# A change to a kernel

A Trainium2 kernel in raw Bass. Each change is traced through the code before it is run; then its result is given, and at the end why.

## The inputs

From the reference program:

~~~python
D_MODEL = 1024
BATCH = 1
SEQ = 256
DEPTH = 1
DEC_BATCH = 1
DEC_SEQ = 512
PAST_LEN = 128
MIX_WIDTH = D_MODEL
HG_HEADS = 4
HG_KEY_DIM = 128
HG_VAL_DIM = (MIX_WIDTH // 2) // HG_HEADS
HG_FWIDTH = HG_HEADS * HG_KEY_DIM
HG_WIDTH = HG_HEADS * HG_VAL_DIM
HG_CHUNK = 64
DA_HEADS = 4
DA_QK_DIM = 64
DA_VAL_DIM = 2 * DA_QK_DIM
DA_QK_WIDTH = DA_HEADS * 2 * DA_QK_DIM
DA_WIDTH = DA_HEADS * DA_VAL_DIM
ROT_DIM = DA_QK_DIM // 4
ROPE_THETA = 500000.0
Q_BLOCK = 128
N_EXPERTS = 16
CAPACITY_FACTOR = 2
D_FF = 2816
NORM_EPS = 1e-6
IN_WIDTHS = (HG_FWIDTH, HG_FWIDTH, HG_FWIDTH, HG_WIDTH, HG_WIDTH, DA_QK_WIDTH, DA_QK_WIDTH, DA_WIDTH)
IN_WIDTH = HG_FWIDTH * 3 + HG_WIDTH * 2 + DA_QK_WIDTH * 2 + DA_WIDTH
kernel_name = "hymba_hgrn2_diffattn_ec_moe_encoder"
_drawn_inputs = setup_inputs
def setup_inputs(seed: int = 0) -> dict:
    key = jax.random.key(seed)
    ks = jax.random.split(key, 20)
    def nrm(k, shape, scale):
        return jax.random.normal(k, shape, jnp.float32) * scale
    def gain(k, shape):
        return 1.0 + 0.02 * jax.random.normal(k, shape, jnp.float32)
    return {
        "x_prompt": nrm(ks[0], (BATCH, SEQ, D_MODEL), 1.0),
        "x_sample": nrm(ks[1], (DEC_BATCH, DEC_SEQ, D_MODEL), 1.0),
        "norm1_w": gain(ks[2], (DEPTH, D_MODEL)),
        "w_in": nrm(ks[3], (DEPTH, D_MODEL, IN_WIDTH), D_MODEL ** -0.5),
        "hg_lb_fwd": nrm(ks[4], (DEPTH + 1, HG_FWIDTH), 0.1),
        "hg_lb_bwd": nrm(ks[5], (DEPTH + 1, HG_FWIDTH), 0.1),
        "hg_norm_w": gain(ks[6], (DEPTH, HG_VAL_DIM)),
        "q_norm_w": gain(ks[7], (DEPTH, DA_QK_DIM)),
        "k_norm_w": gain(ks[8], (DEPTH, DA_QK_DIM)),
        "lambda_q1": nrm(ks[9], (DEPTH, DA_QK_DIM), 0.1),
        "lambda_k1": nrm(ks[10], (DEPTH, DA_QK_DIM), 0.1),
        "lambda_q2": nrm(ks[11], (DEPTH, DA_QK_DIM), 0.1),
        "lambda_k2": nrm(ks[12], (DEPTH, DA_QK_DIM), 0.1),
        "subln_w": gain(ks[13], (DEPTH, DA_VAL_DIM)),
        "w_out": nrm(ks[14], (DEPTH, MIX_WIDTH, D_MODEL), MIX_WIDTH ** -0.5),
        "norm2_w": gain(ks[15], (DEPTH, D_MODEL)),
        "router_w": nrm(ks[16], (DEPTH, D_MODEL, N_EXPERTS), D_MODEL ** -0.5),
        "w1": nrm(ks[17], (DEPTH, N_EXPERTS, D_MODEL, D_FF), D_MODEL ** -0.5),
        "w3": nrm(ks[18], (DEPTH, N_EXPERTS, D_MODEL, D_FF), D_MODEL ** -0.5),
        "w2": nrm(ks[19], (DEPTH, N_EXPERTS, D_FF, D_MODEL), D_FF ** -0.5),
    }
def setup_inputs(seed=0):
    import zlib
    import numpy as np
    out = dict(_drawn_inputs(seed))
    spreads = {}
    factors = {'hg_lb_fwd': 8.0,
     'hg_lb_bwd': 8.0,
     'hg_norm_w': 4.407,
     'q_norm_w': 3.783,
     'k_norm_w': 4.399,
     'lambda_q1': 5.688,
     'lambda_k1': 8.0,
     'subln_w': 3.867,
     'norm2_w': 4.108,
     'lambda_q2': 7.163,
     'lambda_k2': 8.0}
    for name, (base, spread) in spreads.items():
        noise = np.random.default_rng([zlib.crc32(name.encode()), seed]).standard_normal(out[name].shape)
        drawn = base * np.exp(spread * noise) if base else spread * noise
        out[name] = __import__('jax').numpy.asarray(drawn.astype(out[name].dtype))
    for name, factor in factors.items():
        out[name] = (out[name] * factor).astype(out[name].dtype)
    return out
~~~

## The kernel

This version passes the check below. Parts that the changes do not touch are left out, as marked.

~~~python
from contextlib import ExitStack
import numpy as np
import concourse.bass as bass
from concourse import mybir
F32 = mybir.dt.float32
F32R = mybir.dt.float32r
U32 = mybir.dt.uint32
U8 = mybir.dt.uint8
ALU = mybir.AluOpType
ACT = mybir.ActivationFunctionType
AX = mybir.AxisListType
P = 128
D = 1024
KT = D // P
PROMPT, SAMPLE = 256, 512
T = PROMPT + SAMPLE
TILES = T // P
PROMPT_TILES = PROMPT // P
FIRST_TILE = [0, 0, 2, 2, 2, 2]
KEY_TILES = [2, 2, 4, 4, 4, 4]
HEADS = 4
HW = HEADS * P
EPS = 1e-6
QK_DIM = 64
LAM_INIT = 0.2
HC = 256
PIECES = 8 * HW // HC
FM_PIECES = 3 * HW // HC
FM_UNITS = 3 * HEADS
TM_UNITS = (PIECES - FM_PIECES) * TILES
LEVELS = [64, 32, 16, 8, 4, 2, 1]
NL = len(LEVELS)
PER_HEAD = 1 + NL
LUS = HEADS * PER_HEAD
LAG = 3
LU_AT = [LAG + i * (TM_UNITS - LAG) // LUS for i in range(LUS)]
STAGES = 4
STATE_UNITS = [(0, 0), (1, 1), (0, 2), (1, 5), (0, 3), (1, 4), (0, 4), (1, 3)]
ATT_UNITS = TILES * HEADS
WO_AT = TILES + 1
NORM_AT = ATT_UNITS
PROBS = 3
EXPERTS = 16
FF = 2816
FT = FF // P
CAP_P, CAP_S = 2 * PROMPT // EXPERTS, 2 * SAMPLE // EXPERTS
SLOTS = CAP_P + CAP_S
FC = 352
NFC = FF // FC
W2_KT = [3, 3, 3, 3, 3, 3, 2, 2]
W2_AT = [sum(W2_KT[:j]) for j in range(len(W2_KT))]
CHUNKS = 2 * NFC + len(W2_KT)
RING = 6
SPLIT = 3
EARLY = 2
CHUNK = 3 * D
TILES_AFTER = [FC * (c + 1) // P for c in range(NFC)]
T_PER_EXPERT = NFC + 2
def build(nc, x, norm1, w_in, lbf, lbb, hgw, qw, kw, lams, subw, w_out, norm2, rw, w1, w3, w2,
          ident_d, masks_d, cos_d, sin_d, out, tm_d, xt_d):
    perm = ExitStack()
    def sb(stack, name, shape, dt=F32, side="left"):
        return stack.enter_context(nc.sbuf_tensor(name, shape, dt, side=side))
    def sem(name):
        return perm.enter_context(nc.semaphore(name))
    ident = sb(perm, "ident", [P, P])
# ... lines 67 to 74 left out
    lb_raw = sb(perm, "lb_raw", [P, 2, 2, HEADS])
    lb_max = sb(perm, "lb_max", [P, 2, HEADS])
    lb = sb(perm, "lb", [P, 2, HEADS])
    one_minus_lb = sb(perm, "one_minus_lb", [P, 2, HEADS])
    token = sb(perm, "token", [SLOTS, EXPERTS], U32)
    gates = sb(perm, "gates", [SLOTS, EXPERTS])
    stat1 = sb(perm, "stat1", [P, TILES])
    rstd1 = sb(perm, "rstd1", [P, TILES])
# ... lines 83 to 97 left out
    x_in = sb(first, "x_in", [P, TILES, D])
    x_scaled = sb(first, "x_scaled", [P, TILES, D])
    norm1_bc = sb(first, "norm1_bc", [P, D])
# ... lines 101 to 113 left out
    before = ExitStack()
# ... lines 115 to 122 left out
    xh = sb(right, "x_high", [P, KT, T], F32R, "right")
    xlo = sb(right, "x_low", [P, KT, T], F32R, "right")
# ... lines 125 to 170 left out
    hid_l = sb(moe, "hid_low", [P, FT, SLOTS], F32R)
    xe = sb(moe, "xe", [SLOTS, D])
    xeh = sb(moe, "xe_high", [P, KT, SLOTS], F32R)
    xel = sb(moe, "xe_low", [P, KT, SLOTS], F32R)
    y_sb = sb(moe, "y_rows", [SLOTS, D])
    ch = [sb(moe, f"chunk_high{i}", [P, CHUNK], F32R) for i in range(SPLIT)]
    cl = [sb(moe, f"chunk_low{i}", [P, CHUNK], F32R) for i in range(SPLIT)]
    pair = [perm.enter_context(nc.psum_tensor(f"pair{i}", [P, 1024], F32)) for i in range(4)]
    PA, PB, PC, PD = pair
    consts_in = sem("consts_in")
    lb_in = sem("lb_in")
    masks_in = sem("masks_in")
    masks_done = sem("masks_done")
    norm2_in = sem("norm2_in")
    x_tile_in = [sem(f"x_tile_in{i}") for i in range(TILES)]
    w_in_sem = [sem(f"w_piece_in{i}") for i in range(2)]
    setup_v = sem("setup_v")
    setup_a = sem("setup_a")
    x_sq = sem("x_sq")
    x_std = sem("x_std")
    x_rstd = sem("x_rstd")
    xs_ready = sem("xs_ready")
    x_t = sem("x_t")
    xh_done = sem("xh_done")
    xl_done = sem("xl_done")
    wh_done = sem("w_high_done")
# ... lines 197 to 281 left out
    silu_done = sem("silu_done")
    hid_done = sem("hid_done")
    t_mm = sem("t_mm")
    th_done = sem("t_high_done")
    tl_done = sem("t_low_done")
    xe_in = sem("xe_in")
    y_ev = sem("y_evacuated")
    y_out = sem("y_scattered")
    y_free = sem("y_rows_free")
    NCONST = 9
    def tile(t):
        return slice(t * P, (t + 1) * P)
    def level_of(i):
        h, j = divmod(i, PER_HEAD)
        return (h, None) if j == 0 else (h, j - 1)
    def levels_to(i):
        return i + 1 - (i // PER_HEAD + 1)
    def split_slot_free(hc):
        old = hc - 2
        return (fm_mm, 2 * old + 2) if old < FM_PIECES else (tm_mm, TILES * (old - FM_PIECES + 1))
    def scores_of(a):
        return pair[a % 2]
    def logits_bank(t):
        return PA[0:EXPERTS, (t % 2) * 512:(t % 2) * 512 + P]
    def chunk_view(buf, c):
        if c < 2 * NFC:
            return buf[:, 0:KT * FC].rearrange("p (k n) -> p k n", k=KT)
        k = W2_KT[c - 2 * NFC]
        return buf[:, 0:k * D].rearrange("p (k n) -> p k n", k=k)
    def chunk_size(c):
        return KT * FC if c < 2 * NFC else W2_KT[c - 2 * NFC] * D
    def load_chunk(sp, e, c, ahead=0):
        if c < 2 * NFC:
            w, c0 = (w1, w3)[c % 2], c // 2 * FC
            src = w.rearrange("e d n -> (e d) n")[bass.ds(e * D + ahead * D, D), c0:c0 + FC]
        else:
            j = c - 2 * NFC
            src = w2.rearrange("e f n -> (e f) n")[bass.ds(e * FF + (ahead * FF + W2_AT[j] * P), W2_KT[j] * P), :]
        src = src.rearrange("(k p) n -> p k n", p=P)
        sp.dma_start(chunk_view(ring[c % RING], c), src).then_inc(raw_in[c % RING], 16)
    block = perm.enter_context(nc.Block())
    @block.sync
    def _(sp):
        with nc.allow_non_contiguous_dma(reason="small constants in a transposed layout"):
            sp.dma_start(ident[:, :], ident_d).then_inc(consts_in, 16)
            for t in range(TILES):
                sp.dma_start(x_in[:, t, :], x[tile(t), :]).then_inc(x_tile_in[t], 16)
                if t == 0:
                    sp.dma_start(norm1_bc[:, :], norm1.partition_broadcast(P)).then_inc(consts_in, 16)
            for hc in range(2):
                sp.dma_start(raw_w[hc][:, :, :],
                             w_in[:, hc * HC:(hc + 1) * HC].rearrange("(k p) n -> p k n", p=P)).then_inc(w_in_sem[hc], 16)
            for i, d_lb in enumerate((lbf, lbb)):
                for r in range(2):
                    sp.dma_start(lb_raw[:, i, r, :], d_lb[r, :].rearrange("(h k) -> k h", k=P)).then_inc(lb_in, 16)
            for i, w in enumerate((hgw, subw)):
                sp.dma_start(norm_w[:, i, :], w.partition_broadcast(P)).then_inc(consts_in, 16)
            for i, w in enumerate((qw, kw)):
                sp.dma_start(qk_w[:, i, :], w.partition_broadcast(P)).then_inc(consts_in, 16)
            sp.dma_start(cos[:, :, :], cos_d).then_inc(consts_in, 16)
            sp.dma_start(sin[:, :, :], sin_d).then_inc(consts_in, 16)
            sp.dma_start(lam4[:, :, :], lams.partition_broadcast(P)).then_inc(consts_in, 16)
            sp.wait_ge(x_t, TILES)
            sp.dma_start(masks_f[:, :, :], masks_d).then_inc(masks_in, 16)
            for hc in range(PIECES):
                if hc + 2 < PIECES:
                    sp.wait_ge(wl_done, hc + 1)
                    c0 = (hc + 2) * HC
                    sp.dma_start(raw_w[hc % 2][:, :, :],
                                 w_in[:, c0:c0 + HC].rearrange("(k p) n -> p k n", p=P)).then_inc(w_in_sem[hc % 2], 16)
                if hc >= FM_PIECES:
                    for t in range(TILES):
# ... lines 354 to 376 left out
            sp.wait_ge(o_red, TILES)
            sp.dma_start(norm2_bc[:, :], norm2.partition_broadcast(P)).then_inc(norm2_in, 16)
            sp.dma_start(rw_sb[:, :, :], rw.rearrange("(k p) e -> p k e", p=P)).then_inc(norm2_in, 16)
            for t in range(TILES):
# ... lines 381 to 401 left out
            for c in range(EARLY, CHUNKS - RING):
                sp.wait_ge(cl_done, (EXPERTS - 1) * CHUNKS + c + 1)
                load_chunk(sp, EXPERTS - 1, c + RING)
    @block.tensor
    def _(pe):
        def split_mm(dst, a_high, a_low, b_high, b_low, first, last):
            pe.matmul(dst, a_high, b_high, start=first, stop=False)
            pe.matmul(dst, a_high, b_low, start=False, stop=False)
            return pe.matmul(dst, a_low, b_high, start=False, stop=last)
        pe.wait_ge(consts_in, 16 * NCONST)
        for t in range(TILES):
            pe.wait_ge(xs_ready, t + 1)
            if t >= 2:
                pe.wait_ge(xl_done, t - 1)
            for k in range(KT):
                mm = pe.transpose(pair[2 + t % 2][:, tile(k)], x_scaled[:, t, tile(k)], ident[:, :])
            mm.then_inc(x_t, 1)
        pe.wait_ge(xl_done, TILES)
        for u in range(FM_UNITS):
            hc = u // 2
            if u % 2 == 0:
                pe.wait_ge(wl_done, hc + 1)
            if u >= 2:
                if u - 2 < HEADS:
                    pe.wait_ge(q_done, u - 1)
                else:
                    pe.wait_ge(fm_act, u - 1)
            dst = pair[u % 2]
            cols = slice((u % 2) * P, (u % 2 + 1) * P)
            for k in range(KT):
                for d0, d1, x0, x1 in ((0, SAMPLE, PROMPT, T), (512, 512 + PROMPT, 0, PROMPT)):
                    mm = split_mm(dst[:, d0:d1], wh[hc % 2][:, k, cols], wl[hc % 2][:, k, cols],
                                  xh[:, k, x0:x1], xlo[:, k, x0:x1], k == 0, k == KT - 1)
            mm.then_inc(fm_mm, 1)
        def token_major(n):
            hc, t = FM_PIECES + n // TILES, n % TILES
            if t == 0:
                pe.wait_ge(wl_done, hc + 1)
            if n >= 2:
                pe.wait_ge(tm_ev, n - 1)
            dst = PC[:, (n % 2) * 512:(n % 2) * 512 + HC]
            for k in range(KT):
                mm = split_mm(dst, xh[:, k, tile(t)], xlo[:, k, tile(t)], wh[hc % 2][:, k, :],
                              wl[hc % 2][:, k, :], k == 0, k == KT - 1)
            mm.then_inc(tm_mm, 1)
# ... lines 447 to 471 left out
        def updates(w):
            d, t = STATE_UNITS[w]
            pe.wait_ge(kd_ev, w + 1)
            if w == 0:
                pe.wait_ge(v_in, 16)
            if w >= 2:
                pe.wait_ge(s_done, w - 1)
            for h in range(HEADS):
                mm = pe.matmul(PD[:, (w % 2) * 512 + h * P:(w % 2) * 512 + (h + 1) * P],
                               kdec_tm[w % 2][:, tile(h)], v_tm[:, t, tile(h)], start=True, stop=True)
            mm.then_inc(u_mm, 1)
# ... lines 483 to 517 left out
        def transpose_probs(a):
            t, h = divmod(a, HEADS)
            pe.wait_ge(pd_rdy, a + 1)
            if a < 2:
                pe.wait_ge(kd_ev, len(STATE_UNITS))
            else:
                pe.wait_ge(pt_ev, a - 1)
            for k in range(KEY_TILES[t]):
                mm = pe.transpose(PC[:, (a % 2) * 512 + k * P:(a % 2) * 512 + (k + 1) * P],
                                  probs[a % PROBS][:, 0, tile(k)], ident[:, :])
            mm.then_inc(pt_mm, 1)
        def values(a):
            t, h = divmod(a, HEADS)
            pe.wait_ge(pt_ev, a + 1)
            if a == 0:
                pe.wait_ge(av_in, 16)
                pe.wait_ge(s_done, len(STATE_UNITS))
            if h == 0 and t >= 1:
                pe.wait_ge(ao_ev, t)
            for k in range(KEY_TILES[t]):
                mm = pe.matmul(PD[:, tile(h)], probs_t[a % 2][:, tile(k)],
                               av[:, FIRST_TILE[t] + k, tile(h)], start=k == 0, stop=k == KEY_TILES[t] - 1)
            mm.then_inc(pv_mm, 1)
# ... lines 541 to 565 left out
        def transpose_mix(t):
            pe.wait_ge(mix_rdy, t + 1)
            if t == 0:
                pe.wait_ge(pt_ev, ATT_UNITS)
            if t == 1:
                pe.wait_ge(ao_ev, TILES)
            if t >= 2:
                pe.wait_ge(mtl_done, t - 1)
            for k in range(KT):
                mm = pe.transpose(pair[2 + t % 2][:, tile(k)], mixed[:, t, tile(k)], ident[:, :])
            mm.then_inc(mt_mm, 1)
# ... lines 577 to 596 left out
        for t in range(TILES + 2):
# ... lines 598 to 612 left out
            if t >= 2:
                pe.wait_ge(lg_ev, t - 1)
                pe.transpose(PB[:, 512 + (t - 2) * EXPERTS:512 + (t - 1) * EXPERTS], lg_t[:, tile(t - 2)],
                             ident[0:EXPERTS, 0:EXPERTS]).then_inc(lg_done, 1)
        pe.wait_ge(rt_v, 8)
        for j in range(4):
# ... lines 619 to 621 left out
        pe.transpose(PC[0:SLOTS, 0:48], slot_token[:, :], ident[0:48, 0:48])
        pe.transpose(PC[0:SLOTS, 64:112], slot_gate[:, :], ident[0:48, 0:48]).then_inc(rt_t, 1)
        H1, H3 = (PA[:, 0:512], PA[:, 512:1024]), (PB[:, 0:512], PB[:, 512:1024])
        TB = (PC[:, 0:512], PC[:, 512:1024])
        def transpose_rows(j, value):
            if j == 0:
                pe.wait_ge(xe_in, value)
            for k in range(4):
                mm = pe.transpose(TB[j][:, k * SLOTS:(k + 1) * SLOTS], xe[:, tile(4 * j + k)],
                                  ident[0:SLOTS, 0:SLOTS])
            mm.then_inc(t_mm, 1)
# ... lines 633 to 636 left out
            def hid_tiles(fc):
                return range(TILES_AFTER[fc - 1] if fc else 0, TILES_AFTER[fc])
# ... lines 639 to 679 left out
            expert(e, False)
        expert(EXPERTS - 1, True)
    @block.scalar
    def _(act):
        def high_part(hc):
            act.wait_ge(w_in_sem[hc % 2], 16 * (hc // 2 + 1))
            if hc >= 2:
                act.wait_ge(*split_slot_free(hc))
            act.activation(wh[hc % 2][:, :, :], raw_w[hc % 2][:, :, :], ACT.Copy).then_inc(wh_done, 1)
        for t in range(TILES):
            act.wait_ge(x_tile_in[t], 16)
            if t >= 2:
                act.wait_ge(x_sq, t - 1)
            act.activation(pair[t % 2][:, :], x_in[:, t, :], ACT.Square, accum_out=stat1[:, t:t + 1]).then_inc(x_sq, 1)
        act.wait_ge(setup_v, 1)
        act.activation(rstd1[:, :], stat1[:, :], ACT.Sqrt).then_inc(x_std, 1)
        high_part(0)
        for t in range(TILES):
            act.wait_ge(x_t, t + 1)
            act.activation(xh[:, :, tile(t)], pair[2 + t % 2][:, :].rearrange("p (k n) -> p k n", k=KT),
                           ACT.Copy).then_inc(xh_done, 1)
        high_part(1)
        act.wait_ge(setup_v, 6)
        act.activation(lam_s[:, :], lam_s[:, :], ACT.Exp).then_inc(setup_a, 1)
        act.activation(lb_raw[:, :, :, :], lb_raw[:, :, :, :], ACT.Exp).then_inc(setup_a, 1)
        for u in range(FM_UNITS):
            if u % 2 == 0 and u >= 2:
                high_part(u // 2 + 1)
            act.wait_ge(fm_mm, u + 1)
            if u < HEADS:
                if u >= 2:
                    act.wait_ge(q_done, u - 1)
# ... lines 712 to 714 left out
            if u == 0:
                act.wait_ge(x_t, TILES)
            act.activation(dst[:, PROMPT:T], pair[u % 2][:, 0:SAMPLE], ACT.Sigmoid)
            act.activation(dst[:, 0:PROMPT], pair[u % 2][:, 512:512 + PROMPT], ACT.Sigmoid).then_inc(fm_act, 1)
        high_part(FM_PIECES + 1)
        for hd in range(8):
            act.wait_ge(k_done, hd + 1)
            act.activation(gate[:, hd, :], gate[:, hd, :], ACT.Ln).then_inc(ln_done, 1)
        def evacuate_projection(n):
# ... lines 724 to 728 left out
            normed = 4 <= piece < 8
            ins = act.activation(stage[n % STAGES][:, :], src, ACT.Copy).then_inc(stage_full, 1)
            if normed:
                m = n - 4 * TILES
                if m >= 2:
                    act.wait_ge(sq_used, m - 1)
                act.activation(sq[m % 2][:, :], src, ACT.Square).then_inc(sq_full, 1)
                act.wait_ge(sq_full, m + 1)
            act.wait_ge(stage_full, n + 1)
            act.sem_inc(tm_ev, 1)
        def decays(h, d):
            hd = d * 4 + h
            if h >= 1:
                act.wait_ge(fac, 4 * h)
            for t in range(TILES):
                act.activation(e2[d][:, tile(t)], gate[:, hd, tile(t)], ACT.Exp,
                               bias=btot[:, hd, t:t + 1], scale=-1.0).then_inc(e2_done, 1)
            act.wait_ge(e2_done, TILES * (2 * h + d + 1))
            act.activation(gate[:, hd, :], gate[:, hd, :], ACT.Exp).then_inc(e_done, 1)
# ... lines 748 to 764 left out
        act.wait_ge(qk_v, 1)
        act.activation(qk_rstd[:, :, :], qk_ss[:, :, :], ACT.Sqrt).then_inc(qk_std, 1)
        for w in range(len(STATE_UNITS)):
            act.wait_ge(kd_t, w + 1)
            if w >= 2:
                act.wait_ge(u_mm, w - 1)
            act.activation(kdec_tm[w % 2][:, :], PC[:, (w % 2) * 512:(w % 2 + 1) * 512], ACT.Copy).then_inc(kd_ev, 1)
            if w < TILES:
                act.wait_ge(qk_t, w + 1)
                act.activation(qt[:, :, tile(w)], pair[w % 2][:, 0:512].rearrange("p (h n) -> p h n", h=HEADS), ACT.Copy)
                act.activation(kt_[:, :, tile(w)], pair[w % 2][:, 512:1024].rearrange("p (h n) -> p h n", h=HEADS),
                               ACT.Copy).then_inc(qk_ev, 1)
        def evac_probs(a):
            n = KEY_TILES[a // HEADS] * P
            act.wait_ge(pt_mm, a + 1)
            if a >= 2:
                act.wait_ge(pv_mm, a - 1)
            act.activation(probs_t[a % 2][:, 0:n], PC[:, (a % 2) * 512:(a % 2) * 512 + n], ACT.Copy).then_inc(pt_ev, 1)
        def w_out_high(k):
            act.wait_ge(wo_in[k % 2], 16 * (k // 2 + 1))
            act.activation(woh[:, k, :], wo_raw[k % 2][:, :], ACT.Copy).then_inc(woh_done, 1)
        def gate_silu(t):
            act.wait_ge(hg_in[t % 2], 16 * (t // 2 + 1))
            act.activation(hg[t % 2][:, :], hg[t % 2][:, :], ACT.Silu).then_inc(hg_act, 1)
        for a in range(ATT_UNITS + 4):
# ... lines 790 to 801 left out
            if a < TILES:
                act.wait_ge(go_mm, a + 1)
                act.activation(mixed[:, a, 0:512], PD[:, 512:1024], ACT.Copy).then_inc(go_ev, 1)
            if (a - WO_AT) % 2 == 0 and 0 <= (a - WO_AT) // 2 < KT:
                w_out_high((a - WO_AT) // 2)
# ... lines 807 to 809 left out
            if a >= HEADS + 3 and (a - 3) % HEADS == 0:
                t = (a - 3) // HEADS - 1
                act.wait_ge(pv_mm, HEADS * (t + 1))
                act.activation(mixed[:, t, 512:1024], PD[:, 0:512], ACT.Copy).then_inc(ao_ev, 1)
                if t >= 1:
                    act.wait_ge(o_red, t)
                act.wait_ge(ao_ev, t + 1)
                act.wait_ge(go_ev, t + 1)
                act.activation(sq_o[:, :], mixed[:, t, :], ACT.Square).then_inc(o_sq, 1)
            if a == NORM_AT:
                act.wait_ge(o_v, 1)
                act.activation(head_rstd[:, 0:4, :], head_ss[:, 0:4, :], ACT.Sqrt).then_inc(o_std, 1)
        act.wait_ge(o_v, 3)
        act.activation(head_rstd[:, 4:6, :], head_ss[:, 4:6, :], ACT.Sqrt).then_inc(o_std, 1)
        def mix_high(t):
            act.wait_ge(mt_mm, t + 1)
            if t >= 2:
                act.wait_ge(wo_mm, t - 1)
            act.activation(mth[t % 2][:, :, :], pair[2 + t % 2][:, :].rearrange("p (k n) -> p k n", k=KT),
                           ACT.Copy).then_inc(mth_done, 1)
        mix_high(0)
        for t in range(TILES):
# ... lines 832 to 835 left out
            act.wait_ge(h_done, t + 1)
            act.activation(pair[t % 2][:, :], mixed[:, t, :], ACT.Square, accum_out=stat2[:, t:t + 1]).then_inc(h_sq, 1)
            if t == 4:
                act.wait_ge(h_v, 1)
                act.activation(rstd2[:, 0:4], stat2[:, 0:4], ACT.Sqrt).then_inc(h_std, 1)
        def logits(t):
            act.wait_ge(lg_mm, t + 1)
            act.activation(lg_t[:, tile(t)], logits_bank(t), ACT.Copy).then_inc(lg_ev, 1)
        for t in range(TILES):
            if t == 2:
                act.wait_ge(h_v, 3)
                act.activation(rstd2[:, 4:6], stat2[:, 4:6], ACT.Sqrt).then_inc(h_std, 1)
            act.wait_ge(xtt_mm, t + 1)
            if t >= 2:
                act.wait_ge(lg_mm, t - 1)
            act.activation(xtt[t % 2][:, :, :], pair[2 + t % 2][:, :].rearrange("p (k n) -> p k n", k=KT),
                           ACT.Copy).then_inc(xtt_ev, 1)
            if t >= 1:
                logits(t - 1)
# ... lines 855 to 858 left out
        TB = (PC[:, 0:512], PC[:, 512:1024])
        def rows_high(j, value):
            act.wait_ge(t_mm, value)
            act.activation(xeh[:, 4 * j:4 * j + 4, :], TB[j][:, 0:4 * SLOTS].rearrange("p (k n) -> p k n", k=4),
                           ACT.Copy).then_inc(th_done, 1)
        def chunk_high(e, c):
            act.wait_ge(raw_in[c % RING], e * (16 * CHUNKS // RING) + 16 * (c // RING + 1))
            act.wait_ge(used, e * CHUNKS + (c + 1))
            n = chunk_size(c % CHUNKS)
            act.activation(ch[c % SPLIT][:, 0:n], ring[c % RING][:, 0:n], ACT.Copy).then_inc(ch_done, 1)
        def expert(e, last):
            for cc in range(2, CHUNKS + 2):
# ... lines 871 to 877 left out
                if c >= 2 and c % 2 == 0 and c // 2 - 1 < NFC:
# ... lines 879 to 881 left out
                    act.activation(hid_h[:, k0:k1, :],
                                   TB[fc % 2][:, 0:(k1 - k0) * SLOTS].rearrange("p (k n) -> p k n", k=k1 - k0),
                                   ACT.Copy).then_inc(th_done, 1)
                if not last and c in (2 * NFC + 2, 2 * NFC + 3):
                    j = c - 2 * NFC - 2
# ... lines 887 to 900 left out
        with act.Fori(0, EXPERTS - 1) as e:
            expert(e, False)
        expert(EXPERTS - 1, True)
    @block.vector
    def _(dve):
        def low_part(hc):
            dve.wait_ge(wh_done, hc + 1)
            dve.tensor_tensor(wl[hc % 2][:, :, :], raw_w[hc % 2][:, :, :], wh[hc % 2][:, :, :].bitcast(F32),
                              ALU.subtract).then_inc(wl_done, 1)
        dve.wait_ge(x_sq, TILES)
        dve.tensor_scalar(stat1[:, :], stat1[:, :], 1.0 / D, EPS, ALU.mult, ALU.add).then_inc(setup_v, 1)
        dve.wait_ge(x_std, 1)
        dve.reciprocal(rstd1[:, :], rstd1[:, :]).then_inc(x_rstd, 1)
        dve.wait_ge(x_rstd, 1)
        dve.wait_ge(consts_in, 16 * NCONST)
        for t in range(TILES):
            dve.scalar_tensor_tensor(out=x_scaled[:, t, :], in0=x_in[:, t, :], scalar=rstd1[:, t:t + 1],
                                     in1=norm1_bc[:, :], op0=ALU.mult, op1=ALU.mult).then_inc(xs_ready, 1)
        low_part(0)
        for i in range(2):
            dve.tensor_tensor(lam_p[:, i, :], lam4[:, 2 * i, :], lam4[:, 2 * i + 1, :], ALU.mult).then_inc(setup_v, 1)
        dve.wait_ge(lb_in, 64)
        dve.tensor_tensor(lb_max[:, :, :], lb_raw[:, :, 0, :], lb_raw[:, :, 1, :], ALU.max).then_inc(setup_v, 1)
        dve.wait_ge(setup_v, 4)
        dve.tensor_reduce(lam_s[:, :], lam_p[:, :, :], AX.X, ALU.add).then_inc(setup_v, 1)
        for r in range(2):
            ins = dve.tensor_tensor(lb_raw[:, :, r, :], lb_raw[:, :, r, :], lb_max[:, :, :], ALU.subtract)
        ins.then_inc(setup_v, 1)
        for t in range(TILES):
            dve.wait_ge(xh_done, t + 1)
            dve.tensor_tensor(xlo[:, :, tile(t)], pair[2 + t % 2][:, :].rearrange("p (k n) -> p k n", k=KT),
                              xh[:, :, tile(t)].bitcast(F32), ALU.subtract).then_inc(xl_done, 1)
        low_part(1)
        dve.wait_ge(setup_a, 2)
        dve.tensor_tensor(neg_lam[:, :], lam_s[:, 1:2], lam_s[:, 0:1], ALU.subtract).then_inc(setup_v, 1)
        dve.tensor_tensor(lb_max[:, :, :], lb_raw[:, :, 0, :], lb_raw[:, :, 1, :], ALU.add).then_inc(setup_v, 1)
        dve.wait_ge(setup_v, 8)
        dve.tensor_scalar(neg_lam[:, :], neg_lam[:, :], -LAM_INIT, None, ALU.add).then_inc(setup_v, 1)
        dve.reciprocal(lb_max[:, :, :], lb_max[:, :, :]).then_inc(setup_v, 1)
        dve.tensor_scalar(norm_w[:, 1, :], norm_w[:, 1, :], 1.0 - LAM_INIT, None, ALU.mult).then_inc(setup_v, 1)
        dve.wait_ge(setup_v, 11)
        dve.tensor_tensor(lb[:, :, :], lb_raw[:, :, 0, :], lb_max[:, :, :], ALU.mult).then_inc(setup_v, 1)
        dve.wait_ge(setup_v, 12)
        dve.tensor_scalar(one_minus_lb[:, :, :], lb[:, :, :], -1.0, 1.0, ALU.mult, ALU.add).then_inc(setup_v, 1)
        dve.wait_ge(setup_v, 13)
        dve.wait_ge(x_t, TILES)
        for u in range(FM_UNITS):
            if u % 2 == 0 and u >= 2:
                low_part(u // 2 + 1)
            dve.wait_ge(fm_act, u + 1)
            if u < HEADS:
                for d0, d1, p0 in ((PROMPT, T, 0), (0, PROMPT, 512)):
                    ins = dve.scalar_tensor_tensor(out=q_fm[:, u, d0:d1], in0=pair[u % 2][:, p0:p0 + d1 - d0],
                                                   scalar=float(P) ** -0.5, in1=e2[u % 2][:, d0:d1],
                                                   op0=ALU.mult, op1=ALU.mult)
                ins.then_inc(q_done, 1)
            else:
                hd = u - HEADS
                d, h = divmod(hd, HEADS)
                dve.tensor_scalar(gate[:, hd, :], gate[:, hd, :], one_minus_lb[:, d, h:h + 1], lb[:, d, h:h + 1],
                                  ALU.mult, ALU.add).then_inc(f_done, 1)
                dve.wait_ge(f_done, hd + 1)
                dve.tensor_scalar(keys[:, hd, :], gate[:, hd, :], -1.0, 1.0, ALU.mult, ALU.add).then_inc(k_done, 1)
        low_part(FM_PIECES + 1)
        dve.memset(restart[:, :], 1.0).then_inc(scan_v, 1)
# ... lines 966 to 970 left out
        for hd in range(8):
            dve.wait_ge(ln_done, hd + 1)
            dst = gate[:, hd, :] if hd < 4 else lev_tmp[:, :]
            if hd > 4:
                dve.wait_ge(scan_v, done)
            dve.tensor_tensor_scan(dst, restart[:, :], gate[:, hd, :], 0.0, ALU.mult, ALU.add).then_inc(scan_v, 1)
            done += 1
            dve.wait_ge(scan_v, done)
# ... lines 979 to 981 left out
            if hd >= 4:
                dve.tensor_tensor(gate[:, hd, :], lev_tmp[:, :], gate[:, hd, :], ALU.subtract).then_inc(scan_v, 1)
                done += 1
        done += 2
# ... lines 986 to 988 left out
        def halves(a, m):
            v = a.rearrange("p (b s m) -> p b s m", s=2, m=m)
            return v[:, :, 0, :], v[:, :, 1, :]
        def level_buffer(i):
            m = LEVELS[level_of(i)[1]]
            lv = xl[(levels_to(i) - 1) % 3]
            return m, lv, halves(lv[:, 0, :], m), halves(lv[:, 1, :], m)
        def subtract(i):
            h, level = level_of(i)
            if level is None:
# ... lines 999 to 1009 left out
        def multiply(i):
            h, level = level_of(i)
            if level is None:
                return
            m, lv, (key0, key1), _ = level_buffer(i)
            dve.wait_ge(x_exp, levels_to(i))
            dve.tensor_tensor(key0, key0, halves(keys[:, h, :], m)[0], ALU.mult)
            dve.tensor_tensor(key1, key1, halves(keys[:, 4 + h, :], m)[1], ALU.mult)
            dve.tensor_tensor(lv[:, 1, :], lv[:, 1, :], q_fm[:, h, :], ALU.mult).then_inc(x_rdy, 1)
# ... lines 1019 to 1032 left out
        def projection_squares(n):
            m = n - 4 * TILES
            piece, t = divmod(m, TILES)
            dve.wait_ge(sq_full, m + 1)
            dve.tensor_reduce(qk_ss[:, t, piece * 4:piece * 4 + 4],
                              sq[m % 2][:, :].rearrange("p (g n) -> p g n", n=QK_DIM), AX.X, ALU.add).then_inc(sq_used, 1)
        dve.wait_ge(masks_in, 16)
        dve.tensor_copy(masks[:, :, :], masks_f[:, :, :]).then_inc(masks_done, 1)
# ... lines 1041 to 1052 left out
        dve.wait_ge(sq_used, 4 * TILES)
        dve.tensor_scalar(qk_ss[:, :, :], qk_ss[:, :, :], 1.0 / QK_DIM, EPS, ALU.mult, ALU.add).then_inc(qk_v, 1)
        dve.wait_ge(qk_std, 1)
        dve.reciprocal(qk_rstd[:, :, :], qk_rstd[:, :, :]).then_inc(qk_v, 1)
        def state(w):
            d, t = STATE_UNITS[w]
# ... lines 1059 to 1096 left out
        def score_max(a):
            n = KEY_TILES[a // HEADS] * P
            dve.wait_ge(sc_mm, a + 1)
            dve.tensor_reduce(neg_max[:, a, :], scores_of(a)[:, :].rearrange("p (c n) -> p c n", c=2)[:, :, 0:n],
                              AX.X, ALU.max, negate=True).then_inc(mx_v, 1)
            dve.wait_ge(mx_v, a + 1)
            dve.tensor_scalar(neg_max[:, a, :], neg_max[:, a, :], QK_DIM ** -0.5, None, ALU.mult).then_inc(mx_done, 1)
        def difference(a):
            n = KEY_TILES[a // HEADS] * P
            dve.wait_ge(ex_done, a + 1)
            dve.reciprocal(exp_r[:, a, :], exp_sum[:, a, :]).then_inc(pd_v, 1)
            dve.wait_ge(pd_v, 3 * a + 1)
            dve.tensor_tensor(exp_r[:, a, 1:2], exp_r[:, a, 1:2], neg_lam[:, :], ALU.mult).then_inc(pd_v, 1)
            dve.tensor_scalar(probs[a % PROBS][:, 0, 0:n], probs[a % PROBS][:, 0, 0:n], exp_r[:, a, 0:1], None, ALU.mult).then_inc(pd_v, 1)
            dve.wait_ge(pd_v, 3 * a + 3)
            dve.scalar_tensor_tensor(out=probs[a % PROBS][:, 0, 0:n], in0=probs[a % PROBS][:, 1, 0:n], scalar=exp_r[:, a, 1:2],
                                     in1=probs[a % PROBS][:, 0, 0:n], op0=ALU.mult, op1=ALU.add).then_inc(pd_rdy, 1)
        def mean_squares(tiles, red):
            dve.wait_ge(o_red, red)
            dve.tensor_scalar(head_ss[:, tiles, :], head_ss[:, tiles, :], 1.0 / P, EPS, ALU.mult, ALU.add).then_inc(o_v, 1)
        def reciprocal_std(tiles, group):
            dve.wait_ge(o_std, group + 1)
            dve.reciprocal(head_rstd[:, tiles, :], head_rstd[:, tiles, :]).then_inc(o_v, 1)
            dve.wait_ge(o_v, 2 * group + 2)
        def mix(t):
            o = mixed[:, t, :].rearrange("p (g n) -> p g n", n=P)
            o4 = mixed[:, t, :].rearrange("p (s g n) -> p s g n", s=2, n=P)
            dve.tensor_tensor(o, o, head_rstd[:, t, :].unsqueeze(2).to_broadcast([P, 8, P]), ALU.mult).then_inc(mix_v, 1)
            dve.wait_ge(mix_v, 2 * t + 1)
            dve.tensor_tensor(o4, o4, norm_w[:, :, :].unsqueeze(2).to_broadcast([P, 2, 4, P]), ALU.mult).then_inc(mix_v, 1)
            dve.wait_ge(mix_v, 2 * t + 2)
            dve.wait_ge(hg_act, t + 1)
            dve.tensor_tensor(mixed[:, t, 0:512], mixed[:, t, 0:512], hg[t % 2][:, :], ALU.mult).then_inc(mix_rdy, 1)
        def mix_low(t):
            dve.wait_ge(mth_done, t + 1)
            dve.tensor_tensor(mtl[t % 2][:, :, :], pair[2 + t % 2][:, :].rearrange("p (k n) -> p k n", k=KT),
                              mth[t % 2][:, :, :].bitcast(F32), ALU.subtract).then_inc(mtl_done, 1)
# ... lines 1134 to 1224 left out
        TB = (PC[:, 0:512], PC[:, 512:1024])
        def rows_low(j, value):
            dve.wait_ge(th_done, value)
            dve.tensor_tensor(xel[:, 4 * j:4 * j + 4, :], TB[j][:, 0:4 * SLOTS].rearrange("p (k n) -> p k n", k=4),
                              xeh[:, 4 * j:4 * j + 4, :].bitcast(F32), ALU.subtract).then_inc(tl_done, 1)
        def chunk_low(e, c):
            n = chunk_size(c % CHUNKS)
            dve.wait_ge(ch_done, e * CHUNKS + (c + 1))
            dve.tensor_tensor(cl[c % SPLIT][:, 0:n], ring[c % RING][:, 0:n], ch[c % SPLIT][:, 0:n].bitcast(F32),
                              ALU.subtract).then_inc(cl_done, 1)
# ... lines 1235 to 1264 left out
    def _(pool):
        for h in range(HEADS):
            pool.wait_ge(lu_mm, PER_HEAD * (h + 1))
            for d in range(2):
                hd = d * 4 + h
                pool.wait_ge(e_done, 2 * h + d + 1)
                k_factor = e2[0][:, :] if d == 0 else gate[:, hd, :]
                q_factor = gate[:, hd, :] if d == 0 else e2[1][:, :]
                pool.tensor_tensor(keys[:, hd, :], keys[:, hd, :], k_factor, ALU.mult).then_inc(fac, 1)
                pool.wait_ge(fac, 4 * h + 2 * d + 1)
                pool.tensor_tensor(gate[:, hd, :], q_fm[:, h, :], q_factor, ALU.mult).then_inc(fac, 1)
        def gather(e):
            pool.indirect_dma_start(out=xe[:, :], out_offset=None, in_=xt_d,
                                    in_offset=bass.IndirectOffsetOnAxis(ap=token[:, e:e + 1], axis=0),
                                    bounds_check=T - 1).then_inc(xe_in, 16)
        for c in range(EARLY):
            n = chunk_size(c)
            pool.wait_ge(ch_done, c + 1)
            pool.tensor_tensor(cl[c][:, 0:n], ring[c][:, 0:n], ch[c][:, 0:n].bitcast(F32), ALU.subtract).then_inc(early_low, 1)
        pool.wait_ge(route_done, 2)
        pool.sem_inc(y_free, 1)
        pool.wait_ge(xt_out, 16 * TILES)
        gather(0)
        for e in range(EXPERTS):
            if e + 1 < EXPERTS:
                pool.wait_ge(t_mm, e * T_PER_EXPERT + 2)
                gather(e + 1)
            pool.wait_ge(y_ev, e + 2)
            pool.indirect_dma_start(out=out, out_offset=bass.IndirectOffsetOnAxis(ap=token[:, e:e + 1], axis=0),
                                    in_=y_sb[:, :], in_offset=None, bounds_check=T - 1,
                                    compute_op=ALU.add).then_inc(y_out, 16)
            pool.wait_ge(y_out, 16 * (e + 1))
            pool.sem_inc(y_free, 1)
    moe.close()
    perm.close()
def constants():
    ident = np.eye(P, dtype=np.float32)
    j, i = np.arange(P)[:, None], np.arange(P)[None, :]
    masks = np.zeros((P, NL, P), np.float32)
    for l, m in enumerate(LEVELS):
        masks[:, l, :] = (j // (2 * m) == i // (2 * m)) & (j // m != i // m)
    half = QK_DIM // 8
    inv_freq = (1.0 / (500000.0 ** (np.arange(0, 2 * half, 2, dtype=np.float32) / (2 * half)))).astype(np.float32)
    position = np.concatenate([np.arange(PROMPT), np.arange(SAMPLE)]).astype(np.float32)
    angle = (position[:, None] * inv_freq[None, :]).reshape(TILES, P, half).transpose(1, 0, 2)
    return ident, masks, np.ascontiguousarray(np.cos(angle)), np.ascontiguousarray(np.sin(angle))
def kernel(**inputs):
# ... lines 1312 to 1314 left out
    ident, masks, cos, sin = constants()
# ... lines 1316 to 1327 left out
    aps = [nc.dram_tensor(n, a.shape, mybir.dt.from_np(a.dtype), kind="ExternalInput").ap() for n, a in arrays.items()]
    flat = {"norm1", "hgw", "qw", "kw", "subw", "norm2"}
    aps = [ap[0, :] if n in flat else ap[0] if n == "lams" else ap for n, ap in zip(arrays, aps)]
    out = nc.dram_tensor("y", (T, D), F32, kind="ExternalOutput").ap()
    tm_d = nc.dram_tensor("projected", (T, 5 * HW), F32).ap()
    xt_d = nc.dram_tensor("moe_rows", (T, D), F32).ap()
# ... lines 1334 to 1337 left out
~~~

## The check

Each version is built for the chip and then run in the instruction-level simulator with its race detector on. The run must end, and the outputs must be finite and agree with the reference within bounds. A version can fail by a data race, a semaphore race, a deadlock, NaN or inf, wrong values, a read of memory that it has not written, or a refusal by the build. The simulator fills memory that was never written with NaN and refuses most reads of bytes that still belong to an earlier tile. The race detector takes semaphore waits and drains, with what follows from them, as order. Queue order serves between TensorE's matmuls and transposes, except in the row-tile case below; on another engine it does not order a compute instruction's write after an earlier compute instruction's read, whatever the distance. It also counts as data races, when nothing orders them, two engines on one PSUM bank and 32-partition quadrant, reads included; two matmuls from different row tiles of one tiling mode into one bank and quadrant; and two Pool instructions in which different Q7 cores both read or both write the same 16 partitions, the cores being counted from each operand's start partition. A wait on an engine's compute instruction covers its earlier compute instructions. Most reads of SBUF or PSUM bytes last written under another tensor's name are refused, padding included.

## Change 1, to the kernel above

~~~diff
--- before.py
+++ after.py
@@ -26,6 +26,8 @@
 HC = 256
 PIECES = 8 * HW // HC
 FM_PIECES = 3 * HW // HC
+ORDER = [2, 3, 4, 5, 0, 1]
+SAMPLE_TILES = 4
 FM_UNITS = 3 * HEADS
 TM_UNITS = (PIECES - FM_PIECES) * TILES
 LEVELS = [64, 32, 16, 8, 4, 2, 1]
@@ -177,6 +179,8 @@
     cl = [sb(moe, f"chunk_low{i}", [P, CHUNK], F32R) for i in range(SPLIT)]
     pair = [perm.enter_context(nc.psum_tensor(f"pair{i}", [P, 1024], F32)) for i in range(4)]
     PA, PB, PC, PD = pair
+    ident_in = sem("ident_in")
+    norm1_in = sem("norm1_in")
     consts_in = sem("consts_in")
     lb_in = sem("lb_in")
     masks_in = sem("masks_in")
@@ -184,6 +188,8 @@
     norm2_in = sem("norm2_in")
     x_tile_in = [sem(f"x_tile_in{i}") for i in range(TILES)]
     w_in_sem = [sem(f"w_piece_in{i}") for i in range(2)]
+    table_in = sem("table_input")
+    x_mean = sem("x_mean_squares")
     setup_v = sem("setup_v")
     setup_a = sem("setup_a")
     x_sq = sem("x_sq")
@@ -288,7 +294,7 @@
     y_ev = sem("y_evacuated")
     y_out = sem("y_scattered")
     y_free = sem("y_rows_free")
-    NCONST = 9
+    NCONST = 7
     def tile(t):
         return slice(t * P, (t + 1) * P)
     def level_of(i):
@@ -323,17 +329,14 @@
     @block.sync
     def _(sp):
         with nc.allow_non_contiguous_dma(reason="small constants in a transposed layout"):
-            sp.dma_start(ident[:, :], ident_d).then_inc(consts_in, 16)
-            for t in range(TILES):
+            for i, t in enumerate(ORDER):
                 sp.dma_start(x_in[:, t, :], x[tile(t), :]).then_inc(x_tile_in[t], 16)
-                if t == 0:
-                    sp.dma_start(norm1_bc[:, :], norm1.partition_broadcast(P)).then_inc(consts_in, 16)
+                if i == 1:
+                    sp.dma_start(ident[:, :], ident_d).then_inc(ident_in, 16)
+                    sp.dma_start(norm1_bc[:, :], norm1.partition_broadcast(P)).then_inc(norm1_in, 16)
             for hc in range(2):
                 sp.dma_start(raw_w[hc][:, :, :],
                              w_in[:, hc * HC:(hc + 1) * HC].rearrange("(k p) n -> p k n", p=P)).then_inc(w_in_sem[hc], 16)
-            for i, d_lb in enumerate((lbf, lbb)):
-                for r in range(2):
-                    sp.dma_start(lb_raw[:, i, r, :], d_lb[r, :].rearrange("(h k) -> k h", k=P)).then_inc(lb_in, 16)
             for i, w in enumerate((hgw, subw)):
                 sp.dma_start(norm_w[:, i, :], w.partition_broadcast(P)).then_inc(consts_in, 16)
             for i, w in enumerate((qw, kw)):
@@ -341,6 +344,9 @@
             sp.dma_start(cos[:, :, :], cos_d).then_inc(consts_in, 16)
             sp.dma_start(sin[:, :, :], sin_d).then_inc(consts_in, 16)
             sp.dma_start(lam4[:, :, :], lams.partition_broadcast(P)).then_inc(consts_in, 16)
+            for i, d_lb in enumerate((lbf, lbb)):
+                for r in range(2):
+                    sp.dma_start(lb_raw[:, i, r, :], d_lb[r, :].rearrange("(h k) -> k h", k=P)).then_inc(lb_in, 16)
             sp.wait_ge(x_t, TILES)
             sp.dma_start(masks_f[:, :, :], masks_d).then_inc(masks_in, 16)
             for hc in range(PIECES):
@@ -408,15 +414,14 @@
             pe.matmul(dst, a_high, b_high, start=first, stop=False)
             pe.matmul(dst, a_high, b_low, start=False, stop=False)
             return pe.matmul(dst, a_low, b_high, start=False, stop=last)
-        pe.wait_ge(consts_in, 16 * NCONST)
-        for t in range(TILES):
-            pe.wait_ge(xs_ready, t + 1)
-            if t >= 2:
-                pe.wait_ge(xl_done, t - 1)
+        pe.wait_ge(ident_in, 16)
+        for i, t in enumerate(ORDER):
+            pe.wait_ge(xs_ready, i + 1)
+            if i >= 2:
+                pe.wait_ge(xl_done, i - 1)
             for k in range(KT):
-                mm = pe.transpose(pair[2 + t % 2][:, tile(k)], x_scaled[:, t, tile(k)], ident[:, :])
+                mm = pe.transpose(pair[2 + i % 2][:, tile(k)], x_scaled[:, t, tile(k)], ident[:, :])
             mm.then_inc(x_t, 1)
-        pe.wait_ge(xl_done, TILES)
         for u in range(FM_UNITS):
             hc = u // 2
             if u % 2 == 0:
@@ -428,8 +433,10 @@
                     pe.wait_ge(fm_act, u - 1)
             dst = pair[u % 2]
             cols = slice((u % 2) * P, (u % 2 + 1) * P)
-            for k in range(KT):
-                for d0, d1, x0, x1 in ((0, SAMPLE, PROMPT, T), (512, 512 + PROMPT, 0, PROMPT)):
+            for d0, d1, x0, x1, tiles in ((0, SAMPLE, PROMPT, T, SAMPLE_TILES), (512, 512 + PROMPT, 0, PROMPT, TILES)):
+                if u == 0:
+                    pe.wait_ge(xl_done, tiles)
+                for k in range(KT):
                     mm = split_mm(dst[:, d0:d1], wh[hc % 2][:, k, cols], wl[hc % 2][:, k, cols],
                                   xh[:, k, x0:x1], xlo[:, k, x0:x1], k == 0, k == KT - 1)
             mm.then_inc(fm_mm, 1)
@@ -686,20 +693,29 @@
             if hc >= 2:
                 act.wait_ge(*split_slot_free(hc))
             act.activation(wh[hc % 2][:, :, :], raw_w[hc % 2][:, :, :], ACT.Copy).then_inc(wh_done, 1)
-        for t in range(TILES):
+        def squares(i):
+            t = ORDER[i]
             act.wait_ge(x_tile_in[t], 16)
-            if t >= 2:
-                act.wait_ge(x_sq, t - 1)
-            act.activation(pair[t % 2][:, :], x_in[:, t, :], ACT.Square, accum_out=stat1[:, t:t + 1]).then_inc(x_sq, 1)
-        act.wait_ge(setup_v, 1)
-        act.activation(rstd1[:, :], stat1[:, :], ACT.Sqrt).then_inc(x_std, 1)
+            act.activation(x_scaled[:, t, :], x_in[:, t, :], ACT.Square, accum_out=stat1[:, i:i + 1]).then_inc(x_sq, 1)
+        def std(g):
+            act.wait_ge(x_mean, g + 1)
+            act.activation(rstd1[:, 2 * g:2 * g + 2], stat1[:, 2 * g:2 * g + 2], ACT.Sqrt).then_inc(x_std, 1)
+        def x_high(i):
+            act.wait_ge(x_t, i + 1)
+            act.activation(xh[:, :, tile(ORDER[i])], pair[2 + i % 2][:, :].rearrange("p (k n) -> p k n", k=KT),
+                           ACT.Copy).then_inc(xh_done, 1)
+        act.wait_ge(table_in, 1)
+        act.activation(rstd1[:, :], rstd1[:, :], ACT.Sqrt)
+        for g in range(3):
+            squares(2 * g)
+            squares(2 * g + 1)
+            std(g)
+        x_high(0)
         high_part(0)
-        for t in range(TILES):
-            act.wait_ge(x_t, t + 1)
-            act.activation(xh[:, :, tile(t)], pair[2 + t % 2][:, :].rearrange("p (k n) -> p k n", k=KT),
-                           ACT.Copy).then_inc(xh_done, 1)
+        for i in range(1, TILES):
+            x_high(i)
         high_part(1)
-        act.wait_ge(setup_v, 6)
+        act.wait_ge(setup_v, 5)
         act.activation(lam_s[:, :], lam_s[:, :], ACT.Exp).then_inc(setup_a, 1)
         act.activation(lb_raw[:, :, :, :], lb_raw[:, :, :, :], ACT.Exp).then_inc(setup_a, 1)
         for u in range(FM_UNITS):
@@ -907,42 +923,62 @@
             dve.wait_ge(wh_done, hc + 1)
             dve.tensor_tensor(wl[hc % 2][:, :, :], raw_w[hc % 2][:, :, :], wh[hc % 2][:, :, :].bitcast(F32),
                               ALU.subtract).then_inc(wl_done, 1)
-        dve.wait_ge(x_sq, TILES)
-        dve.tensor_scalar(stat1[:, :], stat1[:, :], 1.0 / D, EPS, ALU.mult, ALU.add).then_inc(setup_v, 1)
-        dve.wait_ge(x_std, 1)
-        dve.reciprocal(rstd1[:, :], rstd1[:, :]).then_inc(x_rstd, 1)
-        dve.wait_ge(x_rstd, 1)
+        def mean_and_rstd(g):
+            two = slice(2 * g, 2 * g + 2)
+            dve.wait_ge(x_sq, 2 * g + 2)
+            dve.tensor_scalar(stat1[:, two], stat1[:, two], 1.0 / D, EPS, ALU.mult, ALU.add).then_inc(x_mean, 1)
+            dve.wait_ge(x_std, g + 1)
+            dve.reciprocal(rstd1[:, two], rstd1[:, two]).then_inc(x_rstd, 1)
+            dve.wait_ge(x_rstd, g + 1)
+        def scale(i):
+            t = ORDER[i]
+            dve.scalar_tensor_tensor(out=x_scaled[:, t, :], in0=x_in[:, t, :], scalar=rstd1[:, i:i + 1],
+                                     in1=norm1_bc[:, :], op0=ALU.mult, op1=ALU.mult).then_inc(xs_ready, 1)
+        def x_low(i):
+            dve.wait_ge(xh_done, i + 1)
+            dve.tensor_tensor(xlo[:, :, tile(ORDER[i])], pair[2 + i % 2][:, :].rearrange("p (k n) -> p k n", k=KT),
+                              xh[:, :, tile(ORDER[i])].bitcast(F32), ALU.subtract).then_inc(xl_done, 1)
+        dve.memset(rstd1[:, :], 1.0).then_inc(table_in, 1)
+        mean_and_rstd(0)
+        dve.wait_ge(norm1_in, 16)
+        scale(0)
+        scale(1)
+        mean_and_rstd(1)
+        scale(2)
+        x_low(0)
+        scale(3)
+        x_low(1)
+        mean_and_rstd(2)
+        scale(4)
+        x_low(2)
+        scale(5)
+        x_low(3)
+        low_part(0)
+        x_low(4)
+        x_low(5)
+        low_part(1)
         dve.wait_ge(consts_in, 16 * NCONST)
-        for t in range(TILES):
-            dve.scalar_tensor_tensor(out=x_scaled[:, t, :], in0=x_in[:, t, :], scalar=rstd1[:, t:t + 1],
-                                     in1=norm1_bc[:, :], op0=ALU.mult, op1=ALU.mult).then_inc(xs_ready, 1)
-        low_part(0)
         for i in range(2):
             dve.tensor_tensor(lam_p[:, i, :], lam4[:, 2 * i, :], lam4[:, 2 * i + 1, :], ALU.mult).then_inc(setup_v, 1)
         dve.wait_ge(lb_in, 64)
         dve.tensor_tensor(lb_max[:, :, :], lb_raw[:, :, 0, :], lb_raw[:, :, 1, :], ALU.max).then_inc(setup_v, 1)
-        dve.wait_ge(setup_v, 4)
+        dve.wait_ge(setup_v, 3)
         dve.tensor_reduce(lam_s[:, :], lam_p[:, :, :], AX.X, ALU.add).then_inc(setup_v, 1)
         for r in range(2):
             ins = dve.tensor_tensor(lb_raw[:, :, r, :], lb_raw[:, :, r, :], lb_max[:, :, :], ALU.subtract)
         ins.then_inc(setup_v, 1)
-        for t in range(TILES):
-            dve.wait_ge(xh_done, t + 1)
-            dve.tensor_tensor(xlo[:, :, tile(t)], pair[2 + t % 2][:, :].rearrange("p (k n) -> p k n", k=KT),
-                              xh[:, :, tile(t)].bitcast(F32), ALU.subtract).then_inc(xl_done, 1)
-        low_part(1)
         dve.wait_ge(setup_a, 2)
         dve.tensor_tensor(neg_lam[:, :], lam_s[:, 1:2], lam_s[:, 0:1], ALU.subtract).then_inc(setup_v, 1)
         dve.tensor_tensor(lb_max[:, :, :], lb_raw[:, :, 0, :], lb_raw[:, :, 1, :], ALU.add).then_inc(setup_v, 1)
-        dve.wait_ge(setup_v, 8)
+        dve.wait_ge(setup_v, 7)
         dve.tensor_scalar(neg_lam[:, :], neg_lam[:, :], -LAM_INIT, None, ALU.add).then_inc(setup_v, 1)
         dve.reciprocal(lb_max[:, :, :], lb_max[:, :, :]).then_inc(setup_v, 1)
         dve.tensor_scalar(norm_w[:, 1, :], norm_w[:, 1, :], 1.0 - LAM_INIT, None, ALU.mult).then_inc(setup_v, 1)
+        dve.wait_ge(setup_v, 10)
+        dve.tensor_tensor(lb[:, :, :], lb_raw[:, :, 0, :], lb_max[:, :, :], ALU.mult).then_inc(setup_v, 1)
         dve.wait_ge(setup_v, 11)
-        dve.tensor_tensor(lb[:, :, :], lb_raw[:, :, 0, :], lb_max[:, :, :], ALU.mult).then_inc(setup_v, 1)
+        dve.tensor_scalar(one_minus_lb[:, :, :], lb[:, :, :], -1.0, 1.0, ALU.mult, ALU.add).then_inc(setup_v, 1)
         dve.wait_ge(setup_v, 12)
-        dve.tensor_scalar(one_minus_lb[:, :, :], lb[:, :, :], -1.0, 1.0, ALU.mult, ALU.add).then_inc(setup_v, 1)
-        dve.wait_ge(setup_v, 13)
         dve.wait_ge(x_t, TILES)
         for u in range(FM_UNITS):
             if u % 2 == 0 and u >= 2:
~~~

### Trace

1. The hunks, in diff order.
   - Constants: `ORDER = [2, 3, 4, 5, 0, 1]` and `SAMPLE_TILES = 4` are added.
   - Semaphores: `ident_in`, `norm1_in`, `table_in` and `x_mean` are new. `NCONST` goes from 9 to 7.
   - Sync: x tiles load in `ORDER`; `ident` and `norm1_bc` come after the second tile with their own semaphores; the `lb_raw` loads move later.
   - Tensor: the x transposes follow `ORDER` and count by `i`; the wait for all of `xl_done` is removed; unit 0 waits for `xl_done` 4, then 6; the k loop moves inside the two column ranges.
   - Scalar: squares now go to `x_scaled` instead of `pair[t % 2]`; a warm-up Sqrt on `rstd1` is added; Sqrt runs per group of two tiles; `x_high(0)` comes before `high_part(0)`; the `setup_v` wait falls from 6 to 5.
   - Vector: `rstd1` memset, per-group mean and reciprocal, `scale` and `x_low` interleaved in a hand-written order; `low_part(0)` and `low_part(1)` are placed among them; `setup_v` thresholds drop by one.

2. Constant counts. `consts_in` is now incremented by hgw, subw, qw, kw, cos, sin and lam4, seven transfers, so `16 * NCONST` = 112 is exactly met. The DVE waits for it before its first printed read of `lam4`, and `norm_w` is scaled later still. The PE needs only `ident` at its first transposes and waits `ident_in` 16. `norm1_bc` is first read in `scale(0)`, after `dve.wait_ge(norm1_in, 16)`. `lb_in` still reaches 64. All four counts agree.

3. `setup_v` counts. The mean no longer increments it. Two lambda products give 1 and 2, the max gives 3, and the wait is 3. The reduce gives 4 and the second subtract 5, and ACT waits 5. Then 6 and 7 with a wait of 7; 8, 9 and 10 with a wait of 10; 11 with its wait; 12 with its wait. Closed: every threshold matches.

4. Does the warm-up Sqrt on `rstd1` read unwritten bytes or race? `dve.memset(rstd1[:, :], 1.0).then_inc(table_in, 1)` writes all six columns, and ACT waits `table_in` 1. The later `std(0)` rewrites columns 0:2 on the same engine. It waits `x_mean` 1, which the DVE raises after waiting `x_sq` 2; that wait covers ACT's earlier instructions, the warm-up among them. Ordered.

5. Squares into `x_scaled`. ACT writes `x_scaled[:, 2, :]` and `x_scaled[:, 3, :]` for i = 0 and 1. The DVE overwrites them in `scale(0)` and `scale(1)`, after `x_sq` 2 and `x_std` 1. `accum_out` goes to columns 0 and 1 of `stat1`; the DVE scales exactly those columns, ACT takes their root, and `scale(i)` reads `rstd1[:, i:i + 1]`. Position indexing is consistent, and `scale` uses tile `ORDER[i]` for the data. No unordered pair appears here.

6. PE side. Transpose i = 0 writes `pair[2]` after `xs_ready` 1, and i = 1 writes `pair[3]` after 2. Trip i = 2 waits `xl_done` 1 before it reuses `pair[2]`; trip i = 5 waits 4. Unit 0 first reads columns 256 to 767, tiles 2 to 5; `xl_done` 4 stands for `ORDER[0..3]`, which are those tiles. The second range reads tiles 0 and 1 after 6. Its two accumulation groups lie in separate banks of `pair[0]`, so swapping the loops does not let one group's start clear another's bits.

7. Now the two hand-written orders, ACT against DVE, with values. ACT's order is: warm-up; `squares(0)`, `squares(1)`, `std(0)`; `squares(2)`, `squares(3)`, `std(1)`; `squares(4)`, `squares(5)`, `std(2)`; `x_high(0)`; `high_part(0)`; `x_high(1)` to `x_high(5)`; `high_part(1)`. The DVE's order is: memset; `mean_and_rstd(0)`; `scale(0)`, `scale(1)`; `mean_and_rstd(1)`; `scale(2)`; `x_low(0)`; `scale(3)`; `x_low(1)`; `mean_and_rstd(2)`; and onward.
   First group: ACT raises `x_sq` to 2 and stops at `x_mean` 1. The DVE passes `x_sq` 2, sets `x_mean` to 1 and waits `x_std` 1; ACT supplies it. `scale(0)` and `scale(1)` bring `xs_ready` to 2, and the PE brings `x_t` to 2.
   Second group: ACT raises `x_sq` to 4 and waits `x_mean` 2; the DVE supplies it, receives `x_std` 2, and runs `scale(2)`, so `xs_ready` is 3.

8. Third group. ACT runs `squares(4)` and `squares(5)`, so `x_sq` is 6, and then meets `act.wait_ge(x_mean, g + 1)` with g = 2, that is `x_mean` at least 3. `x_mean` is 2. Its only increment is `ALU.mult, ALU.add).then_inc(x_mean, 1)` in `mean_and_rstd`, and the third call is `mean_and_rstd(2)`.
   The DVE at that moment is in `x_low(0)`, at `dve.wait_ge(xh_done, i + 1)`, that is `xh_done` at least 1. `xh_done` is 0. Its only increment is the Copy in `x_high`, whose first call `x_high(0)` stands after the whole `for g in range(3)` loop, hence after `std(2)`.

9. Could another engine, or reordering, break the pair? The Trainium skill states that the ScalarE and VectorE queues are strict FIFO, so ACT cannot run `x_high(0)` past the blocked Sqrt, nor can the DVE run `mean_and_rstd(2)` past the blocked subtract. No printed line outside those two functions raises `x_mean` or `xh_done`. The PE holds at `xl_done` 1 for i = 2. The Sync engine holds at `x_t` 6, with `x_t` at 2. The cycle is closed: ACT needs `x_mean` 3, which lies behind `x_low(0)`; the DVE needs `xh_done` 1, which lies behind `std(2)`.

10. Remaining places, briefly. `low_part(0)` needs `wh_done` 1 from `high_part(0)`, which lies further on in both queues and is never reached. The later fm loops are unchanged on ACT and DVE. The left-out lines come after these points or are declarations; none can supply the missing increment in the printed sequences.

11. Weighing. The accesses made before the stall were ordered in steps 4 to 6, and no read of unwritten bytes precedes it. The circular wait of step 8 depends on no timing and is met while the x tiles are being normalised. The forecast is that the run stops with ACT waiting on `x_mean` 3 and the DVE on `xh_done` 1.

Verdict before the run: it deadlocks (chance of passing: 2 in 100).

### Result

The version deadlocked.

~~~text
DeadlockException: Deadlock detected!
simulate(): machine quiescent with 45 timeline(s) still parked — deadlock:
  core 0 I-5326: parked on SemWait { wait: SyncWait { sync_type: semaphore, id: 116, ant_name: Some("x_mean_squares"), wait_mode: sem_ge_imm, wait_value: Some(3), wait_reg: None }, receive_overhead_ns: 8 }
  core 0 I-554: parked on SemWait { wait: SyncWait { sync_type: semaphore, id: 125, ant_name: Some("xl_done"), wait_mode: sem_ge_imm, wait_value: Some(1), wait_reg: None }, receive_overhead_ns: 29 }
[cut]
~~~

## Trying a fix

Step 8 found this. The message's `x_mean_squares` at 3 is ACT's wait in `std(2)`, and `xl_done` at 1 is the PE hold of step 9; the rest is cut. Moving `mean_and_rstd(2)` ahead of `x_low(0)` supplies the third increment and keeps ACT's order.

~~~diff
--- before.py
+++ after.py
@@ -946,8 +946,8 @@
         mean_and_rstd(1)
         scale(2)
+        mean_and_rstd(2)
         x_low(0)
         scale(3)
         x_low(1)
-        mean_and_rstd(2)
         scale(4)
         x_low(2)
~~~

`mean_and_rstd(2)` now needs only `x_sq` 6 and `x_std` 3, both raised before `x_high(0)`. Then `xh_done`, `xl_done` and `x_t` advance in turn to 6, and `low_part(0)` finds `wh_done` 1. No count or allocation changes. The remaining risk is a hidden overlap: the lambda and bound reads now follow `x_low(5)`, and left-out declarations may place their tensors under later writes. That seems less likely than a pass. Chance of passing: 86 in 100.

The patched version passed the check.

The pass confirms that moving `mean_and_rstd(2)` ahead of `x_low(0)` cures the cycle, though this version was not run on a chip. It also shows no fault from the overlap that the forecast feared. "needs only `x_sq` 6 and `x_std` 3" leaves out the wait on `x_rstd` 3, which the function raises itself. The first subtracts no longer precede the last group's mean, an overlap that ACT's order already ruled out.

## Why change 1 failed

The rule that decides the case is in the code's order of waits: an increment that one in-order queue awaits must not stand behind a wait that the awaiting queue satisfies only later. The kernel before the change finished its one reciprocal on `rstd1` before any subtract into `xlo`, so no cycle existed. The Trainium skill gives these queues as strict FIFO, so a chip would hang too (not run).

The trace in hindsight. The forecast was right, and step 8 decided it, with step 9 closing off the other engines. The result settles the ACT wait and the wait on `xl_done` 1, as those steps give them. The DVE wait on `xh_done` is not printed and stays a reading of the code, which the patched version's pass supports. No deciding step rested on left-out lines. The patched version leaves the counts, buffers and indices of steps 2 to 6 as they were and passes.

To carry over. When two in-order engines' work is interleaved by hand in groups, write both queues side by side with semaphore values, and check that each wait's increment does not sit behind an instruction that waits for something later in the first queue.
